# A change to a kernel

A Trainium2 kernel in Tile for eight cores. Each change is traced through the code before it is run; then its result is given, and at the end why.

## The inputs

From the reference program:

~~~python
D_MODEL = 1024
BATCH = 1
SEQ = 128
DEPTH = 1
DEC_BATCH = 1
DEC_SEQ = 1024
PAST_LEN = 128
GRID_W = 64
N_HEADS = 4
QK_DIM = 64
V_DIM = 2 * QK_DIM
ATTN_W = N_HEADS * V_DIM
CONV_CH = D_MODEL // 2
DW_WIDTH = 31
D_FF = 2816
FFN_DW_WIDTH = 3
ROPE_THETA = 10000.0
EPS = 1e-6
Q_BLOCK = 128
N_MOD = 6
IN_COLS = 3 * ATTN_W + 2 * CONV_CH + 2 * D_MODEL
kernel_name = 'hybrid_diffattn_conformer_diffusion_step'
_first_inputs = setup_float32
_narrow_inputs = setup_float32
~~~

The reference program's inputs, by name, type and shape, before any split over the cores:

~~~text
x_prompt: bfloat16 [1, 128, 1024]
x_sample: bfloat16 [1, 1024, 1024]
cache_k: bfloat16 [1, 1, 128, 4, 128]
cache_v: bfloat16 [1, 1, 128, 4, 128]
c: bfloat16 [1, 1024]
c_ctx: bfloat16 [1024]
w_ada: bfloat16 [1, 1024, 6144]
b_ada: bfloat16 [1, 6144]
w_norm1: bfloat16 [1, 1024]
w_in: bfloat16 [1, 1024, 4608]
lambda_q1: bfloat16 [1, 64]
lambda_k1: bfloat16 [1, 64]
lambda_q2: bfloat16 [1, 64]
lambda_k2: bfloat16 [1, 64]
w_head_norm: bfloat16 [1, 128]
w_attn_proj: bfloat16 [1, 512, 1024]
w_conv_dw: bfloat16 [1, 31, 512]
conv_ln_g: bfloat16 [1, 512]
conv_ln_b: bfloat16 [1, 512]
w_conv_proj: bfloat16 [1, 512, 1024]
w_out: bfloat16 [1, 1024, 1024]
w_norm2: bfloat16 [1, 1024]
w_up: bfloat16 [1, 1024, 5632]
w_ffn_dw: bfloat16 [1, 3, 5632]
w_down: bfloat16 [1, 2816, 1024]
w_final_norm: bfloat16 [1024]
~~~

## The kernel

This version passes the check below. Parts that the changes do not touch are left out, as marked.

~~~python
import numpy as np
import concourse.bass as bass
import concourse.tile as tile
from concourse import mybir
from concourse.libnrt import PhysicalAddress, logical_to_physical_core_id
from concourse.kernels.custom_comms.operand import get_peer_info
F32 = mybir.dt.float32
F16 = mybir.dt.float16
BF16 = mybir.dt.bfloat16
I32 = mybir.dt.int32
ACT = mybir.ActivationFunctionType
ALU = mybir.AluOpType
AX = mybir.AxisListType
EN = mybir.EngineType
NCORE = 8
P = 128
D = 1024
KD = 8
H = 4
FF = 2816
NFB = 22
INC = 4608
EPS = 1e-6
RG = [list(range(NCORE))]
def input_shard_spec():
    return {}
def _rope_tables():
    T = 1024
    rows = T // 64
    row = np.repeat(np.arange(rows, dtype=np.float32), 64)
    col = np.tile(np.arange(64, dtype=np.float32), rows)
# ... lines 32 to 40 left out
def _consts():
    m = np.zeros((P, P), np.float32)
    for p in range(P):
        m[p ^ 16, p] = 1.0
    return m
def _core_consts():
    m = np.zeros((8, P, 8), np.float32)
    for r in range(8):
        m[r, :, 4] = float(r > 0)
        m[r, :, 5] = float(r < 7)
    return m.reshape(8 * P, 8)
def _to_rank(arm, r):
    log = arm.logical - arm.logical % 8 + r
    dst = PhysicalAddress.from_phys(logical_to_physical_core_id(log, arm.node_id_4), node_id=arm.pa.node_id)
    return dst, get_peer_info(arm.pa, dst)
def _from_ranks(arm):
    n = 0
    for r in range(8):
        src, _ = _to_rank(arm, r)
        n += bin(get_peer_info(src, arm.pa).peer_dma_mask).count("1")
    return n
def kernel(tc, ins, outs):
# ... lines 63 to 66 left out
    y_p, y_s, new_k, new_v = outs
# ... lines 68 to 72 left out
    with contextlib.ExitStack() as es:
# ... lines 74 to 85 left out
        def bank(dt=F32, n=None, name="pb"):
            return ps.tile([P, n or (512 if dt == F32 else 1024)], dt, tag="pb", name=name)
        def bank2(dt=F32, name="S"):
            return psA.tile([P, 1024 if dt == F32 else 2048], dt, tag="S", name=name)
        M = tc.manual_schedule(engines={EN.PE, EN.Activation, EN.DVE, EN.Pool, EN.SP})
        M.__enter__()
        vec1 = sE.tile([49, P], BF16, name="vec1")
        vec2 = sE.tile([P, P], BF16, name="vec2")
        vec3 = sE.tile([P, P], BF16, name="vec3")
# ... lines 95 to 100 left out
        wz = sE.tile([P, 512], BF16, name="wz")
        nc.vector.memset(wz[:], 0.0)
        epst = sb.tile([P, 1], F32, name="epst")
        nc.vector.memset(epst[:], EPS)
        dum = sb.tile([P, 4], F32, name="dum")
# ... lines 106 to 108 left out
        pid = nc.partition_id()
# ... lines 110 to 113 left out
        def wdma(out, in_):
            d = nc.sync.dma_start(out=out, in_=in_)
            if len(wq) >= 3:
                tc.add_manual_dep(d.ins, wq[-3].ins.name, mybir.DependencyInfo(mybir.DependencyClass.Sync, mybir.DependencyReason.DATA), reason="short DMA queue")
            wq.append(d)
            return d
        wa1_t = wp.tile([P, 4096], BF16, tag="w", name="wa1")
        wa1 = wa1_t[:, 0:2048].rearrange("p (k c) -> p k c", k=KD)
        wdma(wa1, w_ada.rearrange("(k p) c -> p k c", p=P)[:, :, bass.ds(pid * 256, 256)])
        xt = sE.tile([P, D], BF16, name="xt")
        nc.sync.dma_start(out=xt[:], in_=xs[bass.ds(pid * 128, 128), :])
        ba = sb.tile([1, 768], BF16, name="ba")
        nc.scalar.dma_start(out=ba[:, 0:256], in_=b_ada[:, bass.ds(pid * 256, 256)])
        xp = sE.tile([16, D], BF16, name="xp")
        nc.scalar.dma_start(out=xp[:], in_=xpr[bass.ds(pid * 16, 16), :])
        def wload(src):
            k = src.shape[0] // P
            t = wp.tile([P, 4096], BF16, tag="w", name="wt")
            v = t[:, 0:k * src.shape[1]].rearrange("p (k c) -> p k c", k=k)
            s = src.rearrange("(k p) c -> p k c", p=P)
            for i in range(2):
                wdma(v[:, i * k // 2:(i + 1) * k // 2, :], s[:, i * k // 2:(i + 1) * k // 2, :])
            return v
        W = {}
        def wmain(nm):
            c0 = {"q": 0, "k": 512, "v": 1024, "u0": 1536, "u1": 2048, "g0": 2560, "g1": 3072, "g2": 3584, "g3": 4096}[nm]
            W[nm] = wload(w_in[:, c0:c0 + 512])
        nc.sync.dma_start(out=vec2[0:124, :], in_=cdw)
        rotf = sE.tile([P, P], F32, name="rotf")
        nc.sync.dma_start(out=rotf[:], in_=const_d[:, :])
        rope = sE.tile([P, 2, P], F32, name="rope")
        nc.sync.dma_start(out=rope[:].rearrange("p a b -> p (a b)"), in_=rope_d[bass.ds(pid * 128, 128), :])
        xh = sE.tile([60, D], BF16, name="xh")
# ... lines 147 to 154 left out
        corec = sb.tile([P, 8], F32, name="corec")
        nc.sync.dma_start(out=corec[:], in_=core_d[bass.ds(pid * 128, 128), :])
        ck = sE.tile([P, 512], BF16, name="ck")
        nc.sync.dma_start(out=ck[:], in_=ins["cache_k"][0, 0].rearrange("t h d -> t (h d)"))
        cvv = sA.tile([P, 512], BF16, name="cvv")
        nc.sync.dma_start(out=cvv[:], in_=ins["cache_v"][0, 0].rearrange("t h d -> t (h d)"))
        lamt = sE.tile([P, 4, 64], BF16, name="lamt")
# ... lines 162 to 165 left out
        idb = sb.tile([P, P], BF16, name="idb")
        onesb = sb.tile([P, P], BF16, name="onesb")
        nc.gpsimd.memset(onesb[:], 1.0)
        nc.gpsimd.affine_select(out=idb[:], in_=onesb[:], pattern=[[-1, P]], compare_op=ALU.is_equal, fill=0.0, base=0, channel_multiplier=1)
        one2 = sb.tile([1, 2], BF16, name="one2")
        nc.vector.memset(one2[:], 1.0)
        ssx = sb.tile([P, 3], F32, name="ssx")
        nc.vector.memset(ssx[:], 1.0)
        onesk = sb.tile([P, P], BF16, name="onesk")
        nc.vector.memset(onesk[:], 1.0 / 1024)
        ones5 = sb.tile([P, P], F16, name="ones5")
        nc.vector.memset(ones5[:], 1.0 / 512)
        ones5b = sb.tile([P, P], BF16, name="ones5b")
        nc.vector.memset(ones5b[:], 1.0 / 512)
        id16 = sb.tile([P, P], F16, name="id16")
        nc.vector.tensor_copy(out=id16[:], in_=idb[:])
        eye16 = sb.tile([16, 16], F32, name="eye16")
        nc.vector.tensor_copy(out=eye16[:], in_=idb[0:16, 0:16])
        mhalf = sb.tile([P, 1], F32, name="mhalf")
        nc.vector.memset(mhalf[:], -0.5)
        def newton(x, shape, pool, nm):
            y = pool.tile(shape, F32, name=nm + "y")
            t = pool.tile(shape, F32, name=nm + "t")
            xm = pool.tile(shape, F32, name=nm + "m")
            nc.vector.tensor_scalar(out=y[:].bitcast(I32), in0=x.bitcast(I32), scalar1=-0.5, scalar2=1597463007.0, op0=ALU.mult, op1=ALU.add)
            nc.vector.tensor_scalar(out=xm[:], in0=x, scalar1=-0.5, scalar2=None, op0=ALU.mult)
            for _ in range(2):
                nc.vector.tensor_tensor(t[:], y[:], xm[:], op=ALU.mult)
                nc.vector.tensor_tensor(t[:], t[:], y[:], op=ALU.mult)
                nc.vector.scalar_tensor_tensor(y[:], t[:], 1.5, y[:], op0=ALU.add, op1=ALU.mult)
            return y
        def rsq(out, x, eps):
            if eps:
                nc.vector.tensor_scalar(out=out, in0=x, scalar1=eps, scalar2=None, op0=ALU.add)
                x = out
            nc.gpsimd.tensor_tensor(out, x, mhalf[0:out.shape[0], :].to_broadcast([out.shape[0], out.shape[-1]]), op=ALU.pow)
        def ada(wa, bslice, n):
            mp = bank()
            for k in range(KD):
                nc.tensor.matmul(mp[0:2, 0:n], lhsT=sc[:, k, :], rhs=wa[:, k, :], start=(k == 0), stop=False)
            nc.tensor.matmul(mp[0:2, 0:n], lhsT=one2[:], rhs=bslice, start=False, stop=True)
            return mp
        def warm(n):
            wb = bank()
            for i in range(n):
                nc.tensor.matmul(wb[:], lhsT=wz[:, 0:P], rhs=wz[:], start=True, stop=True)
        def modT(src, nch):
            mps = bank()
            for c in range(nch):
                nc.tensor.matmul(mps[:, c * 16:c * 16 + 16], lhsT=src[:, c * P:(c + 1) * P], rhs=eye16[:], start=True, stop=True)
            return mps
        all2 = sA.tile([16, 512], F32, name="all2")
        mine2 = sA.tile([2, 512], F32, name="mine2")
        vT = sb.tile([P, 49], F32, name="vT")
        cT = vT[:, 0:16]
        wn1, wn2, wfn = vT[:, 16:24], vT[:, 24:32], vT[:, 32:40]
        hn = vT[:, 48:49]
        junk_t = sE.tile([P, 4, P], F32, tag="t1", name="junk")
        junk = junk_t[:].rearrange("p a b -> p (a b)").bitcast(BF16)
        junk2_t = sE.tile([P, 4, P], F32, tag="t2", name="junk2")
        junk2 = junk2_t[:].rearrange("p a b -> p (a b)").bitcast(BF16)
        xn = sE.tile([P, D], F16, tag="xn", name="xn")
        xpn = sE.tile([16, D], F16, name="xpn")
        qz = sA.tile([P, 2, H, 144], F16, name="qz")
        with tc.collective(replica_groups=RG, shared_outs=[all2[:]], sems=1) as cc:
            warm(6)
            tp = bank(BF16)
            nc.tensor.transpose(tp[:, 0:24], vec1[0:24, :], idb[0:24, 0:24])
            nc.vector.tensor_copy(out=vT[:, 0:24], in_=tp[:, 0:24])
            tcn = sb.tile([P, 16], F32, name="tcn")
            nc.scalar.activation(tcn[:], cT, ACT.Tanh, scale=0.5)
            sc2 = sb.tile([P, 16], F32, name="sc2")
            nc.vector.scalar_tensor_tensor(sc2[:], tcn[:], 1.0, cT, op0=ALU.add, op1=ALU.mult)
            sc = sb.tile([P, KD, 2], F16, name="sc")
            nc.vector.tensor_scalar(out=sc[:].rearrange("p k j -> p j k"), in0=sc2[:].rearrange("p (j k) -> p j k", j=2),
                                    scalar1=0.5, scalar2=None, op0=ALU.mult)
            warm(4)
            mp1 = ada(wa1, ba[:, 0:256], 256)
            sent = nc.vector.tensor_copy(out=mine2[:, 0:256], in_=mp1[0:2, 0:256])
            tc.add_manual_dep(hold1.ins, sent.ins.name, mybir.DependencyInfo(mybir.DependencyClass.Sync, mybir.DependencyReason.DATA), reason="exchange first")
            inc = cc.remote_dma_broadcast_einops(all2[:, 0:256], mine2[:, 0:256], remote_sem=cc.sems[0], repeat="R p f -> S (R p) f")
            cc.wait_inc(cc.sems[0], inc, acquire=[all2[:, 0:256]])
        nc.scalar.activation(junk, xt[:], ACT.Square, accum_out=ssx[:, 0:1])
        nc.scalar.activation(junk2[0:16, :], xp[:], ACT.Square, accum_out=ssx[0:16, 1:2])
# ... lines 250 to 253 left out
        nc.scalar.dma_start(out=vec3[:], in_=fdw[0:128, :])
        nc.scalar.dma_start(out=ba[:, 256:768], in_=b_ada[:, bass.ds(pid * 512 + 2048, 512)])
        rx = sb.tile([P, 3], F32, name="rx")
        for j in range(2):
            rsq(rx[:, j:j + 1], ssx[:, j:j + 1], D * EPS)
            src, dst, n = ((xt, xn, P), (xp, xpn, 16))[j]
            for hf in range(2):
                fs = slice(hf * 512, hf * 512 + 512)
                nc.vector.tensor_scalar(out=dst[:, fs], in0=src[:, fs], scalar1=rx[0:n, j:j + 1], scalar2=32.0, op0=ALU.mult, op1=ALU.mult)
        nc.gpsimd.memset(qz[64:128, 0, :, :], 0.0)
        nc.gpsimd.memset(qz[0:64, 1, :, :], 0.0)
        warm(5)
        xnT = sE.tile([P, KD, 144], F16, name="xnT")
        xnTp = [bank(F16) for _ in range(2)]
        for kk in range(KD):
            nc.tensor.transpose(xnTp[kk // 4][:, kk % 4 * 144:kk % 4 * 144 + 128], xn[:, kk * P:(kk + 1) * P], id16[:])
        warm(2)
        for kk in range(KD):
            nc.tensor.transpose(xnTp[kk // 4][:, kk % 4 * 144 + 128:kk % 4 * 144 + 144], xpn[:, kk * P:(kk + 1) * P], id16[0:16, 0:16])
        nc.vector.tensor_copy(out=xnT[:, 0:4, :], in_=xnTp[0][:, 0:576].rearrange("p (k t) -> p k t", k=4))
        nc.scalar.copy(xnT[:, 4:8, :], xnTp[1][:, 0:576].rearrange("p (k t) -> p k t", k=4))
        diags = {}
        def mkdiag(blk):
            diag = wk.tile([P, 31, P], BF16, tag="diag", bufs=3, name="diag")
            for a, b in ((0, 11), (11, 21), (21, 31)):
                nc.gpsimd.affine_select(out=diag[:, a:b, :], in_=cvwv[:, blk, a:b].unsqueeze(2).to_broadcast([P, b - a, P]),
                                        pattern=[[0, b - a], [-1, P]], compare_op=ALU.is_equal, fill=0.0, base=0, channel_multiplier=1)
            diags[blk] = diag
        warm(2)
        rotm = sA.tile([P, P], F16, name="rotm")
        nc.vector.tensor_copy(out=rotm[:], in_=rotf[:])
        m1p = modT(all2, 2)
        mod1 = sb.tile([P, 2, 8, 2], F32, name="mod1")
        nc.vector.tensor_copy(out=mod1[:].rearrange("p a (r c) j -> p c (a r) j", c=2), in_=m1p[:, 0:32].rearrange("p (c r j) -> p c r j", c=2, r=8))
        A1 = sb.tile([P, 8, 2], F32, name="A1")
        nc.vector.scalar_tensor_tensor(A1[:], mod1[:, 1, :, :], 1.0, wn1.unsqueeze(2).to_broadcast([P, 8, 2]), op0=ALU.add, op1=ALU.mult)
        warm(3)
        h1T = sA.tile([P, KD, 144], F16, name="h1T")
        h1U = sA.tile([P, KD, 204], F16, name="h1U")
        hp_ = sE.tile([P, KD, 16], F32, name="hp_")
        nc.gpsimd.tensor_tensor(hp_[:], xnT[:, :, 128:144], A1[:, :, 1].unsqueeze(2).to_broadcast([P, KD, 16]), op=ALU.mult)
        nc.gpsimd.tensor_tensor(h1T[:, :, 128:144], hp_[:], mod1[:, 0, :, 1].unsqueeze(2).to_broadcast([P, KD, 16]), op=ALU.add)
        for kk in range(KD):
            if kk in (2, 5, 7):
                nc.scalar.activation(h1T[:, kk, 0:128], xnT[:, kk, 0:128], ACT.Identity, scale=A1[:, kk, 0:1], bias=mod1[:, 0, kk, 0:1])
            else:
                nc.vector.tensor_scalar(out=h1T[:, kk, 0:128], in0=xnT[:, kk, 0:128], scalar1=A1[:, kk, 0:1], scalar2=mod1[:, 0, kk, 0:1],
# ... lines 301 to 303 left out
        tpc = bank(BF16)
        nc.tensor.transpose(tpc[:, 0:124], vec2[0:124, :], idb[0:124, 0:124])
        cvwb = sA.tile([P, 124], BF16, name="cvwb")
        cvwv = cvwb[:].rearrange("p (j b) -> p b j", b=4)
        def proj(w, c, h, dst):
            for kk in range(KD):
                nc.tensor.matmul(dst, lhsT=w[:, kk, c * P:(c + 1) * P], rhs=h[:, kk, :], start=(kk == 0), stop=(kk == KD - 1))
        kmsg = sA.tile([P, 576], F16, name="kmsg")
        vmsg = sA.tile([P, 512], F16, name="vmsg")
        vpm = sA.tile([16, 512], F16, name="vpm")
        cosb = rope[:, 0, :].unsqueeze(1).to_broadcast([P, 4, P])
        sinb = rope[:, 1, :].unsqueeze(1).to_broadcast([P, 4, P])
        def qk(nm, filler=None):
            scl = 0.125 if nm == "q" else 1.0
            pre = sE.tile([P, 4, P], F16, tag="pre", name="pre")
            t1 = sE.tile([P, 4, P], F32, tag="t1", name="t1")
            t2 = sE.tile([P, 4, P], F32, tag="t2", name="t2")
            o2 = kmsg[:, 512:576].rearrange("p (h t) -> p h t", h=H)
            for hp in range(2):
# ... lines 323 to 326 left out
                pv = pt[:, 0:288].rearrange("p (b t) -> p b t", b=2)
                nc.scalar.activation(pre[:, hs, :], pv[:, :, 0:128], ACT.Copy, scale=scl)
                if nm == "k":
                    nc.scalar.activation(o2[:, hs, :], pv[:, :, 128:144], ACT.Copy, scale=scl)
                else:
                    for br in range(2):
                        rr = slice(br * 64, br * 64 + 64)
                        nc.scalar.activation(qz[rr, br, hs, 128:144], pv[rr, :, 128:144], ACT.Copy, scale=scl)
                nc.vector.scalar_tensor_tensor(t1[:, hs, :], pv[:, :, 0:128], scl, cosb[:, 0:2, :], op0=ALU.mult, op1=ALU.mult)
            for hp in range(2):
# ... lines 337 to 349 left out
        kva = sA.tile([P, NCORE, 576], F16, name="kva")
        vva = sA.tile([P, NCORE, 512], F16, name="vva")
        vpa = sA.tile([P, 512], F16, name="vpa")
        with tc.collective(replica_groups=RG, shared_outs=[kva[:], vva[:], vpa[:]], sems=3) as cc:
            vt = bank()
            def vpart(a, b):
                for kk in range(a, b):
                    nc.tensor.matmul(vt[:], lhsT=h1T[:, kk, 0:128], rhs=W["v"][:, kk, :], start=(kk == 0), stop=(kk == KD - 1))
            ksent = qk("k", lambda hp: vpart(0, 1) if hp == 0 else vpart(1, 3))
            tc.add_manual_dep(wq[hold3].ins, ksent.ins.name, mybir.DependencyInfo(mybir.DependencyClass.Sync, mybir.DependencyReason.DATA), reason="exchange first")
            i1 = cc.remote_dma_broadcast_einops(kva[:], kmsg[:], remote_sem=cc.sems[0], repeat="R p f -> S p R f")
            vpart(3, 8)
            kready = nc.scalar.copy(vmsg[:], vt[:])
            i3 = cc.remote_dma_broadcast_einops(vva[:], vmsg[:], remote_sem=cc.sems[2], repeat="R p f -> S p R f")
            nc.vector.tensor_scalar(out=cvwb[:], in0=tpc[:, 0:124], scalar1=0.5, scalar2=None, op0=ALU.mult)
            nc.vector.tensor_copy(out=h1U[:, :, 15:143], in_=h1T[:, :, 0:128])
            nc.vector.tensor_copy(out=h1U[:, :, 173:189], in_=h1T[:, :, 128:144])
            xhn = sE.tile([60, D], F16, name="xhn")
            nc.vector.tensor_scalar(out=xhn[:], in0=xh[:], scalar1=rx[0:60, 2:3], scalar2=32.0, op0=ALU.mult, op1=ALU.mult)
            vt2 = bank()
            for kk in range(KD):
                nc.tensor.matmul(vt2[0:16, :], lhsT=h1T[:, kk, 128:144], rhs=W["v"][:, kk, :], start=(kk == 0), stop=(kk == KD - 1))
            nc.scalar.copy(vpm[:], vt2[0:16, :])
            i2 = cc.remote_dma_broadcast_einops(vpa[:], vpm[:], remote_sem=cc.sems[1], repeat="R p f -> S (R p) f")
            cc.wait_inc(cc.sems[0], i1, acquire=[kva[:]])
            cc.wait_inc(cc.sems[2], i3, acquire=[vva[:]])
            cc.wait_inc(cc.sems[1], i2, acquire=[vpa[:]])
        mkdiag(0)
        mkdiag(1)
        xhT = sE.tile([P, 480], F16, name="xhT")
        xhTp = bank(F16)
        for kk in range(KD):
            nc.tensor.transpose(xhTp[:, kk * 60:kk * 60 + 60], xhn[:, kk * P:(kk + 1) * P], id16[0:60, 0:60])
        nc.scalar.copy(xhT[:], xhTp[:, 0:480])
        hm_t = sE.tile([P, 4, P], F32, name="hm")
        hm = hm_t[:].rearrange("p a b -> p (a b)")[:, 0:480].rearrange("p (k j t) -> p k j t", k=KD, j=2)
# ... lines 386 to 391 left out
        lp = sE.tile([P, 2, 64], F32, name="lp")
        nc.vector.tensor_tensor(lp[:], lamt[:].rearrange("p (a b) c -> p a b c", b=2)[:, :, 0, :],
                                lamt[:].rearrange("p (a b) c -> p a b c", b=2)[:, :, 1, :], op=ALU.mult)
        ls = sb.tile([P, 2], F32, name="ls")
        nc.vector.tensor_reduce(ls[:], lp[:], axis=AX.X, op=ALU.add)
        le = sb.tile([P, 2], F32, name="le")
        nc.scalar.activation(le[:], ls[:], ACT.Exp)
        nlam = sb.tile([P, 1], F32, name="nlam")
        nc.vector.scalar_tensor_tensor(nlam[:], le[:, 1:2], -0.2, le[:, 0:1], op0=ALU.add, op1=ALU.subtract)
        ckT = sA.tile([P, 512], BF16, name="ckT")
        tpk = bank(BF16)
        for h in range(H):
            nc.tensor.transpose(tpk[:, h * P:(h + 1) * P], ck[:, h * P:(h + 1) * P], idb[:])
        nc.scalar.copy(ckT[:], tpk[:, 0:512])
        xT = sb.tile([P, KD, 144], BF16, name="xT")
        def xT_tr(g):
            t = bank(BF16)
            for k in range(4):
                kk = g * 4 + k
                nc.tensor.transpose(t[:, k * 144:k * 144 + 128], xt[:, kk * P:(kk + 1) * P], idb[:])
                nc.tensor.transpose(t[:, k * 144 + 128:k * 144 + 144], xp[:, kk * P:(kk + 1) * P], idb[0:16, 0:16])
            nc.scalar.copy(xT[:, g * 4:(g + 1) * 4, :], t[:, 0:576].rearrange("p (k t) -> p k t", k=4))
        hold2 = len(wq)
        wmain("u0")
        tc.add_manual_dep(wq[hold2].ins, kready.ins.name, mybir.DependencyInfo(mybir.DependencyClass.Sync, mybir.DependencyReason.DATA), reason="exchange first")
        wmain("g0")
        wa2 = wload(w_ada[:, bass.ds(pid * 512 + 2048, 512)])
        wmain("g1")
        wmain("g2")
        wmain("g3")
        qk("q", xT_tr)
        tp2 = bank(BF16)
        nc.tensor.transpose(tp2[:, 0:128], vec2[:], idb[:])
        nc.tensor.transpose(tp2[:, 128:256], vec3[:], idb[:])
        nc.tensor.transpose(tp2[:, 256:305], vec1[0:49, :], idb[0:49, 0:49])
        nc.vector.tensor_copy(out=vT[:, 24:49], in_=tp2[:, 280:305])
        fwv = sb.tile([P, 132], F32, name="fwv")
        nc.vector.tensor_copy(out=fwv[:, 0:128], in_=tp2[:, 128:256])
        nc.vector.tensor_copy(out=fwv[:, 128:132], in_=tp2[:, 124:128])
        hn8 = sb.tile([P, 1], F32, name="hn8")
        nc.vector.tensor_scalar(out=hn8[:], in0=hn, scalar1=0.8, scalar2=None, op0=ALU.mult)
        lnh = sb.tile([P, 8], F32, name="lnh")
        nc.vector.tensor_scalar(out=lnh[:], in0=vT[:, 40:48], scalar1=0.5, scalar2=None, op0=ALU.mult)
        sC = sA.tile([P, 8, P], F32, name="sC")
        mxC = sb.tile([P, 8], F32, name="mxC")
        for g in range(2):
            scp = bank()
            for i in range(4):
                h, br = (g * 4 + i) // 2, i % 2
                nc.tensor.matmul(scp[:, i * P:(i + 1) * P], lhsT=qz[:, br, h, 0:128], rhs=ckT[:, h * P:(h + 1) * P], start=True, stop=True)
            nc.scalar.copy(sC[:, g * 4:g * 4 + 4, :].rearrange("p a b -> p (a b)"), scp[:])
            nc.vector.tensor_reduce(mxC[:, g * 4:g * 4 + 4], sC[:, g * 4:g * 4 + 4, :], axis=AX.X, op=ALU.max)
        sEc.__exit__(None, None, None)
        es_t = tc.sbuf_pool(name="sT", bufs=1, reuse_waits="tile")
        sT = es_t.__enter__()
        glu = sA.tile([P, 4, 204], BF16, name="glu")
        thu = {}
        def u_gate(hp):
            u2 = bank()
            for b in range(2):
                proj(W["u1"], hp * 2 + b, h1U, u2[:, b * 204:(b + 1) * 204])
            th = sA.tile([P, 408], F16, name="th%d" % hp)
            nc.scalar.activation(th[:], u2[:, 0:408], ACT.Tanh, scale=0.5)
            thu[hp] = th
        st = {}
        oS = sA.tile([P, 5, P], F32, name="oS")
        r1s = sb.tile([P, 5], F32, name="r1s")
        kpv = kva[:, :, 512:576].rearrange("p r (h t) -> p r h t", h=H)
        def combine(h, s1, s2, p1, p2, out):
            cf = wk.tile([P, 2], F32, tag="cf", name="cf")
            nc.vector.reciprocal(r1s[:, h:h + 1], s1)
            nc.vector.reciprocal(cf[:, 0:1], s2)
            nc.vector.scalar_tensor_tensor(cf[:, 1:2], s1, cf[:, 0:1], nlam[:], op0=ALU.mult, op1=ALU.mult)
            nc.vector.scalar_tensor_tensor(out, p2, cf[:, 1:2], p1, op0=ALU.mult, op1=ALU.add)
        def prompt_scores():
# ... lines 467 to 471 left out
            nmx = sb.tile([P, 2], F32, name="pnmx")
            nc.vector.tensor_reduce(nmx[:], sp[:, 0:256].rearrange("p (b t) -> p b t", b=2), axis=AX.X, op=ALU.max, negate=True)
            pp = sA.tile([P, 2, P], F32, name="ppr")
            sm = sb.tile([P, 2], F32, name="psm")
            for br in range(2):
                nc.scalar.activation(pp[:, br, :], sp[:, br * 128:br * 128 + 128], ACT.Exp, bias=nmx[:, br:br + 1], accum_out=sm[:, br:br + 1])
            return pp, sm
        def prompt_comb(pp, sm):
            ap_ = sA.tile([P, P], BF16, name="ap_")
            combine(0, sm[:, 0:1], sm[:, 1:2], pp[:, 0, :], pp[:, 1, :], ap_[:])
            st["ap"] = ap_
        def prompt_tr():
            ap_ = st["ap"]
            apt = bank(BF16)
            nc.tensor.transpose(apt[:, 0:P], ap_[:], idb[:])
            apT = sA.tile([P, P], BF16, name="apT")
            nc.scalar.copy(apT[:], apt[:, 0:P])
            st["apT"] = apT
        def prompt_av():
            apT = st["apT"]
            opp = bank(name="opp")
            for h in range(H):
                nc.tensor.matmul(opp[h * 32:(h + 1) * 32, 0:P], lhsT=apT[:, h * 32:(h + 1) * 32], rhs=vpa[:, h * P:(h + 1) * P],
                                 start=True, stop=True, tile_position=(0, h * 32))
            nc.scalar.copy(oS[:, 0, :], opp[:, 0:P])
        def scores(h, br):
            q_l = qz[:, br, h, 0:128]
            S = bank2()
# ... lines 500 to 502 left out
            mx = wk.tile([P, 4], F32, tag="mx", name="mx")
            nc.vector.tensor_reduce(mx[:, 1:2], S[:], axis=AX.X, op=ALU.max)
            nc.vector.tensor_scalar(out=mx[:, 2:3], in0=mx[:, 1:2], scalar1=mxC[:, i:i + 1], scalar2=-1.0, op0=ALU.max, op1=ALU.mult)
            pr = sT.tile([P, 1152], F32, tag="pr%d" % br, bufs=2 - br, name="pr")
            sm = wk.tile([P, 3], F32, tag="sm%d" % br, name="sm")
            nc.scalar.activation(pr[:, 0:1024], S[:], ACT.Exp, bias=mx[:, 2:3], accum_out=sm[:, 0:1])
            nc.scalar.activation(pr[:, 1024:1152], sC[:, i, :], ACT.Exp, bias=mx[:, 2:3], accum_out=sm[:, 1:2])
            st[h, br] = (pr, sm)
        def comb(h):
            aa = sT.tile([P, 1152], BF16, tag="aa", name="aa")
            (p1, s1), (p2, s2) = st[h, 0], st[h, 1]
            for sm in (s1, s2):
                nc.vector.tensor_tensor(sm[:, 2:3], sm[:, 0:1], sm[:, 1:2], op=ALU.add)
            combine(1 + h, s1[:, 2:3], s2[:, 2:3], p1[:], p2[:], aa[:])
            st["aa", h] = aa
        def tr(h):
            aa = st["aa", h]
            aT = sT.tile([P, 1152], BF16, tag="aT", bufs=2, name="aT")
            for (c0, c1) in ((0, 5), (5, 9)):
                at = bank(BF16)
                for c in range(c0, c1):
                    nc.tensor.transpose(at[:, (c - c0) * P:(c - c0 + 1) * P], aa[:, c * P:(c + 1) * P], idb[:])
                nc.scalar.copy(aT[:, c0 * P:c1 * P], at[:, 0:(c1 - c0) * P])
            st["aT", h] = aT
        def avm(h):
            aT = st["aT", h]
            op_ = bank(name="opsum")
            for c in range(9):
                rhs = vva[:, c, h * P:(h + 1) * P] if c < 8 else cvv[:, h * P:(h + 1) * P]
                nc.tensor.matmul(op_[:, 0:P], lhsT=aT[:, c * P:(c + 1) * P], rhs=rhs, start=(c == 0), stop=(c == 8))
            nc.scalar.copy(oS[:, 1 + h, :], op_[:, 0:P])
        tg = sb.tile([P, 16, 144], F16, name="tg")
        def gates(g):
            for gi in range(g * 4, g * 4 + 4, 2):
                gp = bank()
                for b in range(2):
                    proj(W["g%d" % g], (gi + b) % 4, h1T, gp[:, b * 144:(b + 1) * 144])
                nc.scalar.activation(tg[:, gi:gi + 2, :].rearrange("p a b -> p (a b)"), gp[:, 0:288], ACT.Tanh, scale=0.5)
        def u_lin(hp):
            u1 = bank()
            for b in range(2):
                proj(W["u0"], hp * 2 + b, h1U, u1[:, b * 204:(b + 1) * 204])
            nc.vector.scalar_tensor_tensor(glu[:, hp * 2:hp * 2 + 2, :].rearrange("p a b -> p (a b)"), thu[hp][:], 1.0, u1[:, 0:408],
                                           op0=ALU.add, op1=ALU.mult)
            for (d0, mcol) in ((0, 4), (143, 5), (158, 4), (189, 5)):
                nc.gpsimd.tensor_scalar(out=glu[:, hp * 2:hp * 2 + 2, d0:d0 + 15], in0=glu[:, hp * 2:hp * 2 + 2, d0:d0 + 15],
                                        scalar1=corec[:, mcol:mcol + 1], scalar2=None, op0=ALU.mult)
        cv = sA.tile([P, 4, 144], F16, name="cv")
        def conv(blk):
            cp = bank()
            for j in range(31):
                nc.tensor.matmul(cp[:, 0:174], lhsT=diags[blk][:, j, :], rhs=glu[:, blk, j:j + 174], start=(j == 0), stop=(j == 30))
            nc.scalar.copy(cv[:, blk, 0:128], cp[:, 0:128])
            nc.scalar.copy(cv[:, blk, 128:144], cp[:, 158:174])
        cd = sA.tile([P, 4, 144], F32, name="cd")
        cvs = sA.tile([P, 4, 144], BF16, name="cvs")
        def ln_mean():
            mu = bank()
            for blk in range(4):
                nc.tensor.matmul(mu[:, 0:144], lhsT=ones5[:], rhs=cv[:, blk, :], start=(blk == 0), stop=(blk == 3))
            nc.vector.tensor_tensor(cd[:], cv[:], mu[:, 0:144].unsqueeze(1).to_broadcast([P, 4, 144]), op=ALU.subtract)
            csq = sA.tile([P, 4, 144], BF16, name="csq")
            nc.scalar.activation(csq[:], cd[:], ACT.Square)
            return csq
        def ln_var(csq):
            va = bank()
            for blk in range(4):
                nc.tensor.matmul(va[:, 0:144], lhsT=ones5b[:], rhs=csq[:, blk, :], start=(blk == 0), stop=(blk == 3))
            vas = sA.tile([P, 144], F32, name="vas")
            nc.scalar.activation(vas[:], va[:, 0:144], ACT.Identity, bias=epst[:])
            rl = newton(vas[:], [P, 144], sA, "rl")
            nc.vector.tensor_tensor(cd[:], cd[:], rl[:].unsqueeze(1).to_broadcast([P, 4, 144]), op=ALU.mult)
            tz = sA.tile([P, 4, 144], F16, name="tz")
            for blk in range(4):
                nc.scalar.activation(tz[:, blk, :], cd[:, blk, :], ACT.Tanh, scale=lnh[:, blk:blk + 1], bias=lnh[:, 4 + blk:5 + blk])
            for blk in range(4):
                nc.vector.tensor_scalar(out=cd[:, blk, :], in0=cd[:, blk, :], scalar1=lnh[:, blk:blk + 1], scalar2=lnh[:, 4 + blk:5 + blk], op0=ALU.mult, op1=ALU.add)
            nc.vector.scalar_tensor_tensor(cvs[:], tz[:], 1.0, cd[:], op0=ALU.add, op1=ALU.mult)
        wcp = wload(ins["w_conv_proj"][0])
        wap = wload(ins["w_attn_proj"][0])
        m2 = sA.tile([P, KD, 144], BF16, name="m2")
        def conv_proj():
            for gi in range(0, 8, 2):
                cp = bank()
                for b in range(2):
                    for k in range(4):
                        nc.tensor.matmul(cp[:, b * 144:(b + 1) * 144], lhsT=wcp[:, k, (gi + b) * P:(gi + b + 1) * P], rhs=cvs[:, k, :],
                                         start=(k == 0), stop=(k == 3))
                nc.vector.scalar_tensor_tensor(m2[:, gi:gi + 2, :].rearrange("p a b -> p (a b)"), tg[:, 8 + gi:10 + gi, :].rearrange("p a b -> p (a b)"), 1.0,
                                               cp[:, 0:288], op0=ALU.add, op1=ALU.mult)
        def ada2():
            with tc.collective(replica_groups=RG, shared_outs=[all2[:]], sems=1) as cc:
                mp2 = ada(wa2, ba[:, 256:768], 512)
                nc.vector.tensor_copy(out=mine2[:], in_=mp2[0:2, :])
                inc = cc.remote_dma_broadcast_einops(all2[:], mine2[:], remote_sem=cc.sems[0], repeat="R p f -> S (R p) f")
                cc.wait_inc(cc.sems[0], inc, acquire=[all2[:]])
        mod2 = sb.tile([P, 4, 8, 2], F32, name="mod2")
        A2 = sb.tile([P, 8, 2], F32, name="A2")
        G1 = sb.tile([P, 8, 2], F32, name="G1")
        halm = sb.tile([P, 2, 8, 4], F32, name="halm")
        def ada2_vec():
            m2p = modT(all2, 4)
            nc.vector.tensor_copy(out=mod2[:].rearrange("p a (r c) j -> p c (a r) j", c=4), in_=m2p[:, 0:64].rearrange("p (c r j) -> p c r j", c=4, r=8))
            nc.vector.scalar_tensor_tensor(A2[:], mod2[:, 2, :, :], 1.0, wn2.unsqueeze(2).to_broadcast([P, 8, 2]), op0=ALU.add, op1=ALU.mult)
            nc.vector.tensor_scalar(out=G1[:], in0=mod2[:, 0, :, :], scalar1=0.5, scalar2=None, op0=ALU.mult)
            for i, src in enumerate((A2[:], mod2[:, 1, :, :])):
                nc.vector.tensor_tensor(halm[:, i, :, :].rearrange("p k (j s) -> p k j s", j=2), src.unsqueeze(3).to_broadcast([P, 8, 2, 2]),
                                        corec[:, 4:6].unsqueeze(1).unsqueeze(1).to_broadcast([P, 8, 2, 2]), op=ALU.mult)
        on = sA.tile([P, 5, P], BF16, name="on")
        def onorm(a, b):
            n = b - a
            nm = "n%d" % a
            def t(shape, name):
                return sA.tile(shape, F32, name=name + nm)
            om = t([P, n], "om")
            nc.vector.tensor_reduce(om[:], oS[:, a:b, :], axis=AX.X, op=ALU.max, apply_absolute_value=True)
            oi = t([P, n], "oi")
            nc.vector.tensor_scalar(out=oi[:], in0=om[:], scalar1=1e-15, scalar2=None, op0=ALU.max)
            nc.vector.reciprocal(oi[:], oi[:])
            on0 = t([P, n, P], "on0")
            nc.vector.tensor_tensor(on0[:], oS[:, a:b, :], oi[:].unsqueeze(2).to_broadcast([P, n, P]), op=ALU.mult)
# ... lines 624 to 626 left out
            nc.vector.tensor_tensor(om[:], om[:], r1s[:, a:b], op=ALU.mult)
            nc.vector.tensor_scalar(out=om[:], in0=om[:], scalar1=1e-15, scalar2=None, op0=ALU.max)
            im = t([P, n], "im")
            nc.vector.reciprocal(im[:], om[:])
            oe = t([P, 2, n], "oe")
            nc.vector.scalar_tensor_tensor(oe[:, 0, :], im[:], EPS, im[:], op0=ALU.mult, op1=ALU.mult)
            nc.vector.scalar_tensor_tensor(oe[:, 0, :], oss[:], 1.0 / P, oe[:, 0, :], op0=ALU.mult, op1=ALU.add)
            nc.vector.tensor_scalar(out=oe[:, 1, :], in0=oss[:], scalar1=1e-30, scalar2=None, op0=ALU.max)
            orq = t([P, 2, n], "orq")
            rsq(orq[:].rearrange("p a b -> p (a b)"), oe[:].rearrange("p a b -> p (a b)"), 0.0)
# ... lines 637 to 686 left out
        oT = sb.tile([P, H, 144], BF16, name="oT")
        ot = bank(BF16)
        for h in range(5):
            nc.tensor.transpose(ot[:, h * P:(h + 1) * P], on[:, h, :], idb[:])
        nc.vector.tensor_scalar(out=oT[:, :, 0:128], in0=ot[:, 128:640].rearrange("p (h t) -> p h t", h=H), scalar1=hn8[:], scalar2=None, op0=ALU.mult)
        nc.vector.tensor_scalar(out=oT[:, :, 128:144], in0=ot[:, 0:128].rearrange("p (h t) -> p h t", h=H)[:, :, 16:32], scalar1=hn8[:],
                                scalar2=None, op0=ALU.mult)
        wo = [wload(ins["w_out"][0][:, i * 512:(i + 1) * 512]) for i in range(2)]
        mT = sb.tile([P, KD, 144], BF16, name="mT")
        for gi in range(0, 8, 2):
# ... lines 697 to 701 left out
            m1 = wk.tile([P, 288], F32, tag="m1", name="m1")
            nc.vector.scalar_tensor_tensor(m1[:], tg[:, gi:2 + gi, :].rearrange("p a b -> p (a b)"), 1.0, ap2[:, 0:288], op0=ALU.add, op1=ALU.mult)
            nc.vector.tensor_tensor(mT[:, gi:gi + 2, :].rearrange("p a b -> p (a b)"), m1[:], m2[:, gi:gi + 2, :].rearrange("p a b -> p (a b)"), op=ALU.add)
        nc.scalar.activation(dum[:, 1:2], epst[:], ACT.Sqrt)
        M.__exit__(None, None, None)
        nkp = bank(F16)
        kpc = sA.tile([P, H, P], F16, name="kpc")
# ... lines 709 to 711 left out
        nk = sA.tile([P, 512], BF16, name="nk")
        nc.scalar.copy(nk[:], nkp[:, 0:512])
        nv = sA.tile([P, 512], BF16, name="nv")
        nc.gpsimd.tensor_copy(out=nv[:], in_=vpa[:])
        nc.scalar.dma_start(out=new_k[0, 0].rearrange("t h d -> t (h d)"), in_=nk[:])
        nc.scalar.dma_start(out=new_v[0, 0].rearrange("t h d -> t (h d)"), in_=nv[:])
        es_t.__exit__(None, None, None)
        sAc.__exit__(None, None, None)
        wkA.__exit__(None, None, None)
        psAc.__exit__(None, None, None)
        psc.__exit__(None, None, None)
        ps5 = es.enter_context(tc.psum_pool(name="ps5", bufs=8, reuse_waits="tile"))
        def bank(dt=F32, n=None, name="pc"):
            return ps5.tile([P, n or (512 if dt == F32 else 1024)], dt, tag="pc", name=name)
        wk = es.enter_context(tc.sbuf_pool(name="wkB", bufs=5, reuse_waits="tile"))
        sB = es.enter_context(tc.sbuf_pool(name="sB", bufs=1, reuse_waits="tile"))
        x1 = sB.tile([P, KD, 144], F32, name="x1")
        sq1 = sB.tile([P, KD, 144], BF16, name="sq1")
        he = sB.tile([P, 4, KD], F32, name="he")
        hall = sB.tile([P, NCORE, 32], F32, name="hall")
        h2T = sB.tile([P, KD, 148], BF16, name="h2T")
        hcc = es.enter_context(contextlib.ExitStack())
        cc = hcc.enter_context(tc.collective(replica_groups=RG, shared_outs=[hall[:]], sems=1))
        for gi in range(0, 8, 2):
            pt = bank()
            for b in range(2):
                blk = gi + b
                for kk in range(KD):
                    nc.tensor.matmul(pt[:, b * 144:(b + 1) * 144], lhsT=wo[blk // 4][:, kk, (blk % 4) * P:(blk % 4 + 1) * P], rhs=mT[:, kk, :],
                                     start=(kk == 0), stop=(kk == KD - 1))
            for b in range(2):
                blk = gi + b
                for j, (lo, hi) in enumerate(((0, 128), (128, 144))):
                    nc.vector.scalar_tensor_tensor(x1[:, blk, lo:hi], pt[:, b * 144 + lo:b * 144 + hi], G1[:, blk, j:j + 1], xT[:, blk, lo:hi],
                                                   op0=ALU.mult, op1=ALU.add)
            nc.scalar.activation(sq1[:, gi:gi + 2, :], x1[:, gi:gi + 2, :], ACT.Square)
        nc.vector.tensor_copy(out=he[:, 0:2, :].rearrange("p j k -> p k j"), in_=x1[:, :, 0:128:127])
        nc.vector.tensor_copy(out=he[:, 2:4, :].rearrange("p j k -> p k j"), in_=x1[:, :, 128:144:15])
        s2 = bank()
        for kk in range(KD):
            nc.tensor.matmul(s2[:, 0:144], lhsT=onesk[:], rhs=sq1[:, kk, :], start=(kk == 0), stop=(kk == KD - 1))
        r2 = sb.tile([P, 144], F32, name="r2")
        r2s = sb.tile([P, 144], F32, name="r2s")
        nc.scalar.activation(r2s[:], s2[:, 0:144], ACT.Sqrt, bias=epst[:])
        nc.scalar.activation(dum[:, 2:3], r2s[:, 0:1], ACT.Silu)
        r2e = sb.tile([P, 4], F32, name="r2e")
        nc.vector.reciprocal(r2e[:, 0:2], r2s[:, 0:128:127])
        nc.vector.reciprocal(r2e[:, 2:4], r2s[:, 128:144:15])
        hen = sB.tile([P, 4, KD], F32, name="hen")
        hsent = nc.vector.tensor_tensor(hen[:], he[:], r2e[:].unsqueeze(2).to_broadcast([P, 4, KD]), op=ALU.mult)
        inc = cc.remote_dma_broadcast_einops(hall[:], hen[:].rearrange("p j k -> p (j k)"), remote_sem=cc.sems[0], repeat="R p f -> S p R f")
        nc.vector.reciprocal(r2[:], r2s[:])
        hx = sB.tile([P, KD, 144], F32, name="hx")
        r2b = r2[:].unsqueeze(1).to_broadcast([P, 2, 144])
        for g in range(4):
            nc.vector.tensor_tensor(hx[:, g * 2:g * 2 + 2, :], x1[:, g * 2:g * 2 + 2, :], r2b, op=ALU.mult)
        for kk in range(KD):
            if kk < 5:
                nc.scalar.activation(h2T[:, kk, 1:129], hx[:, kk, 0:128], ACT.Identity, scale=A2[:, kk, 0:1], bias=mod2[:, 1, kk, 0:1])
            else:
                nc.vector.tensor_scalar(out=h2T[:, kk, 1:129], in0=hx[:, kk, 0:128], scalar1=A2[:, kk, 0:1], scalar2=mod2[:, 1, kk, 0:1],
                                        op0=ALU.mult, op1=ALU.add)
        hpx = sb.tile([P, KD, 16], F32, name="hpx")
        nc.vector.tensor_tensor(hpx[:], hx[:, :, 128:144], A2[:, :, 1].unsqueeze(2).to_broadcast([P, KD, 16]), op=ALU.mult)
        nc.vector.tensor_tensor(h2T[:, :, 131:147], hpx[:], mod2[:, 1, :, 1].unsqueeze(2).to_broadcast([P, KD, 16]), op=ALU.add)
        cc.wait_inc(cc.sems[0], inc, acquire=[hall[:]])
        hcc.close()
        hs = sB.tile([P, KD, 4], F32, name="hs")
        for i, (nb, j) in enumerate(((lm, 1), (rm, 0), (lm, 3), (rm, 2))):
            nc.vector.tensor_tensor(hs[:, :, i], hall[:, bass.ds(nb, 1), j * 8:(j + 1) * 8].rearrange("p r k -> p (r k)"), halm[:, 0, :, i], op=ALU.mult)
        nc.vector.tensor_tensor(h2T[:, :, 0:130:129], hs[:, :, 0:2], halm[:, 1, :, 0:2], op=ALU.add)
        nc.vector.tensor_tensor(h2T[:, :, 130:148:17], hs[:, :, 2:4], halm[:, 1, :, 2:4], op=ALU.add)
        w_up = ins["w_up"][0]
        w_dn = ins["w_down"][0]
        act = sB.tile([P, NFB, 144], BF16, name="act")
        GRP = 2
        for g in range(NFB // GRP):
            wu_t = wp.tile([P, 4096], BF16, tag="w", name="wu")
            wu = wu_t[:].rearrange("p (k c) -> p k c", k=KD)
            for half in range(2):
                d = wdma(out=wu[:, :, half * 256:(half + 1) * 256],
                         in_=w_up[:, half * FF + g * 256:half * FF + (g + 1) * 256].rearrange("(k p) c -> p k c", p=P))
                if g == 7 and half == 0:
                    tc.add_manual_dep(d.ins, hsent.ins.name, mybir.DependencyInfo(mybir.DependencyClass.Sync, mybir.DependencyReason.DATA), reason="exchange first")
            cvd = wk.tile([P, 2, 2, 146], F32, tag="cvd", name="cvd")
            for half in range(2):
                up = bank()
                for b in range(GRP):
                    for kk in range(KD):
                        nc.tensor.matmul(up[:, b * 148:(b + 1) * 148], lhsT=wu[:, kk, half * 256 + b * P:half * 256 + (b + 1) * P], rhs=h2T[:, kk, :],
                                         start=(kk == 0), stop=(kk == KD - 1))
                for b in range(GRP):
                    blk = half * NFB + g * GRP + b
                    o = cvd[:, half, b, :]
                    nc.scalar.activation(o, up[:, b * 148 + 1:b * 148 + 147], ACT.Copy, scale=fwv[:, 44 + blk:45 + blk])
                    nc.vector.scalar_tensor_tensor(o, up[:, b * 148:b * 148 + 146], fwv[:, blk:blk + 1], o, op0=ALU.mult, op1=ALU.add)
                    nc.vector.scalar_tensor_tensor(o, up[:, b * 148 + 2:b * 148 + 148], fwv[:, 88 + blk:89 + blk], o, op0=ALU.mult, op1=ALU.add)
            si = wk.tile([P, 2, 146], F32, tag="si", name="si")
            nc.scalar.activation(si[:], cvd[:, 0, :, :], ACT.Silu)
            nc.gpsimd.tensor_tensor(act[:, g * 2:g * 2 + 2, 0:128], si[:, :, 0:128], cvd[:, 1, :, 0:128], op=ALU.mult)
            nc.gpsimd.tensor_tensor(act[:, g * 2:g * 2 + 2, 128:144], si[:, :, 130:146], cvd[:, 1, :, 130:146], op=ALU.mult)
        wd = []
        for i in range(6):
            k0 = i * 4
            k1 = min(NFB, k0 + 4)
            wd.append(wload(w_dn[k0 * P:k1 * P, :]))
        x2w = sB.tile([P, KD, 144], BF16, name="x2w")
        sq2 = sB.tile([P, KD, 144], BF16, name="sq2")
        for bp in range(4):
            dp = bank(name="dp")
            for b in range(2):
                blk = bp * 2 + b
                for k in range(NFB):
                    nc.tensor.matmul(dp[:, b * 144:(b + 1) * 144], lhsT=wd[k // 4][:, k % 4, blk * P:(blk + 1) * P], rhs=act[:, k, :],
                                     start=(k == 0), stop=(k == NFB - 1))
            for b in range(2):
                blk = bp * 2 + b
                for j, (lo, hi) in enumerate(((0, 128), (128, 144))):
                    nc.vector.scalar_tensor_tensor(x1[:, blk, lo:hi], dp[:, b * 144 + lo:b * 144 + hi], mod2[:, 3, blk, j:j + 1], x1[:, blk, lo:hi],
                                                   op0=ALU.mult, op1=ALU.add)
                nc.scalar.activation(sq2[:, blk, :], x1[:, blk, :], ACT.Square)
                nc.scalar.activation(x2w[:, blk, :], x1[:, blk, :], ACT.Copy, scale=wfn[:, blk:blk + 1])
        s3 = bank()
        for kk in range(KD):
            nc.tensor.matmul(s3[:, 0:1], lhsT=sq2[:, kk, 0:128], rhs=onesk[:, 0:1], start=(kk == 0), stop=(kk == KD - 1))
        for kk in range(KD):
            nc.tensor.matmul(s3[0:16, 1:2], lhsT=sq2[:, kk, 128:144], rhs=onesk[:, 0:1], start=(kk == 0), stop=(kk == KD - 1))
        r3 = sb.tile([P, 2], F32, name="r3")
        nc.scalar.activation(r3[:, 0:1], s3[:, 0:1], ACT.Sqrt, bias=epst[:])
        nc.scalar.activation(r3[0:16, 1:2], s3[0:16, 1:2], ACT.Sqrt, bias=epst[0:16, :])
        nc.vector.reciprocal(r3[:, 0:1], r3[:, 0:1])
        nc.vector.reciprocal(r3[0:16, 1:2], r3[0:16, 1:2])
        yt = bank(BF16)
        yt2 = bank(BF16)
        for kk in range(KD):
            nc.tensor.transpose(yt[:, kk * P:(kk + 1) * P], x2w[:, kk, 0:128], idb[:])
            nc.tensor.transpose(yt2[0:16, kk * P:(kk + 1) * P], x2w[:, kk, 128:144], idb[:])
        ym = sB.tile([P, D], BF16, name="ym")
        ypm = sB.tile([16, D], BF16, name="ypm")
        nc.vector.tensor_scalar(out=ym[:], in0=yt[:], scalar1=r3[:, 0:1], scalar2=None, op0=ALU.mult)
        nc.vector.tensor_scalar(out=ypm[:], in0=yt2[0:16, :], scalar1=r3[0:16, 1:2], scalar2=None, op0=ALU.mult)
        ya = sB.tile([P, NCORE, D], BF16, name="ya")
        ypa = sB.tile([P, D], BF16, name="ypa")
        with tc.collective(replica_groups=RG, shared_outs=[ya[:], ypa[:]], sems=2) as cc:
            for arm in tc.SwitchCoreId(engines=[EN.Pool, EN.SP, EN.Activation], n=128):
                r = arm.logical % 8
                dst, peer = _to_rank(arm, 0)
                cc.remote_dma(ypa[r * 16:(r + 1) * 16, :], ypm[:], remote_sem=cc.sems[1], pid=peer.peer_pid, routing_id=peer.peer_routing_id,
                              dma_engine_mask=peer.peer_dma_mask)
                cc.remote_dma(ya[:, r, :], ym[:], remote_sem=cc.sems[0], pid=peer.peer_pid, routing_id=peer.peer_routing_id,
                              dma_engine_mask=peer.peer_dma_mask)
                if r == 0:
                    n = _from_ranks(arm)
                    cc.wait_inc(cc.sems[1], n, acquire=[ypa[:]])
                    cc.wait_inc(cc.sems[0], n, acquire=[ya[:]])
                    nc.scalar.dma_start(out=y_p[0], in_=ypa[:])
                    nc.sync.dma_start(out=y_s[0].rearrange("(r p) d -> p r d", p=P), in_=ya[:])
~~~

## The check

Each version is built for the chip and then run in the instruction-level simulator with its race detector on. The run must end, and the outputs must be finite and agree with the reference within bounds. A version can fail by a data race, a semaphore race, a deadlock, NaN or inf, wrong values, a read of memory that it has not written, or a refusal by the build. The simulator fills memory that was never written with NaN and refuses most reads of bytes that still belong to an earlier tile. Tile gives a tile its slot at its first write; tiles of one tag take their slots in the order in which the code first writes them, while other ready work may be reordered; a deadlock over slots is found when the kernel is built.

## Change 1, to the kernel above

~~~diff
--- before.py
+++ after.py
@@ -817,7 +817,16 @@
             wd.append(wload(w_dn[k0 * P:k1 * P, :]))
         x2w = sB.tile([P, KD, 144], BF16, name="x2w")
         sq2 = sB.tile([P, KD, 144], BF16, name="sq2")
-        for bp in range(4):
+        ym = sB.tile([P, D + 2], BF16, name="ym")
+        ypm = sB.tile([16, D + 2], BF16, name="ypm")
+        ya = sB.tile([P, NCORE, D + 2], BF16, name="ya")
+        ypa = sB.tile([P, D + 2], BF16, name="ypa")
+        nc.scalar.activation(dum[:, 3:4], si[:, 0, 0:1], ACT.Sqrt, scale=0.0, bias=epst[:])
+        cc = es.enter_context(tc.collective(replica_groups=RG, shared_outs=[ya[:], ypa[:]], sems=3))
+        def to_rank0(arm, out, in_, sem):
+            _, peer = _to_rank(arm, 0)
+            cc.remote_dma(out.bitcast(I32), in_.bitcast(I32), remote_sem=cc.sems[sem], pid=peer.peer_pid, routing_id=peer.peer_routing_id, dma_engine_mask=peer.peer_dma_mask)
+        def down(bp):
             dp = bank(name="dp")
             for b in range(2):
                 blk = bp * 2 + b
@@ -829,8 +838,21 @@
                 for j, (lo, hi) in enumerate(((0, 128), (128, 144))):
                     nc.vector.scalar_tensor_tensor(x1[:, blk, lo:hi], dp[:, b * 144 + lo:b * 144 + hi], mod2[:, 3, blk, j:j + 1], x1[:, blk, lo:hi],
                                                    op0=ALU.mult, op1=ALU.add)
+                nc.scalar.activation(x2w[:, blk, :], x1[:, blk, :], ACT.Copy, scale=wfn[:, blk:blk + 1])
                 nc.scalar.activation(sq2[:, blk, :], x1[:, blk, :], ACT.Square)
-                nc.scalar.activation(x2w[:, blk, :], x1[:, blk, :], ACT.Copy, scale=wfn[:, blk:blk + 1])
+        def rows(hf):
+            yt = bank(BF16)
+            for kk in range(hf * 4, hf * 4 + 4):
+                nc.tensor.transpose(yt[:, (kk % 4) * P:(kk % 4 + 1) * P], x2w[:, kk, 0:128], idb[:])
+            nc.vector.tensor_copy(out=ym[:, hf * 512:hf * 512 + 512], in_=yt[:, 0:512])
+        down(0)
+        down(1)
+        down(2)
+        rows(0)
+        for arm in tc.SwitchCoreId(engines=[EN.Pool], n=128):
+            to_rank0(arm, ya[:, arm.logical % 8, 0:512], ym[:, 0:512], 0)
+        down(3)
+        rows(1)
         s3 = bank()
         for kk in range(KD):
             nc.tensor.matmul(s3[:, 0:1], lhsT=sq2[:, kk, 0:128], rhs=onesk[:, 0:1], start=(kk == 0), stop=(kk == KD - 1))
@@ -839,30 +861,25 @@
         r3 = sb.tile([P, 2], F32, name="r3")
         nc.scalar.activation(r3[:, 0:1], s3[:, 0:1], ACT.Sqrt, bias=epst[:])
         nc.scalar.activation(r3[0:16, 1:2], s3[0:16, 1:2], ACT.Sqrt, bias=epst[0:16, :])
-        nc.vector.reciprocal(r3[:, 0:1], r3[:, 0:1])
-        nc.vector.reciprocal(r3[0:16, 1:2], r3[0:16, 1:2])
-        yt = bank(BF16)
+        nc.vector.reciprocal(ym[:, D:D + 2].bitcast(F32), r3[:, 0:1])
+        nc.vector.reciprocal(ypm[:, D:D + 2].bitcast(F32), r3[0:16, 1:2])
         yt2 = bank(BF16)
         for kk in range(KD):
-            nc.tensor.transpose(yt[:, kk * P:(kk + 1) * P], x2w[:, kk, 0:128], idb[:])
             nc.tensor.transpose(yt2[0:16, kk * P:(kk + 1) * P], x2w[:, kk, 128:144], idb[:])
-        ym = sB.tile([P, D], BF16, name="ym")
-        ypm = sB.tile([16, D], BF16, name="ypm")
-        nc.vector.tensor_scalar(out=ym[:], in0=yt[:], scalar1=r3[:, 0:1], scalar2=None, op0=ALU.mult)
-        nc.vector.tensor_scalar(out=ypm[:], in0=yt2[0:16, :], scalar1=r3[0:16, 1:2], scalar2=None, op0=ALU.mult)
-        ya = sB.tile([P, NCORE, D], BF16, name="ya")
-        ypa = sB.tile([P, D], BF16, name="ypa")
-        with tc.collective(replica_groups=RG, shared_outs=[ya[:], ypa[:]], sems=2) as cc:
-            for arm in tc.SwitchCoreId(engines=[EN.Pool, EN.SP, EN.Activation], n=128):
-                r = arm.logical % 8
-                dst, peer = _to_rank(arm, 0)
-                cc.remote_dma(ypa[r * 16:(r + 1) * 16, :], ypm[:], remote_sem=cc.sems[1], pid=peer.peer_pid, routing_id=peer.peer_routing_id,
-                              dma_engine_mask=peer.peer_dma_mask)
-                cc.remote_dma(ya[:, r, :], ym[:], remote_sem=cc.sems[0], pid=peer.peer_pid, routing_id=peer.peer_routing_id,
-                              dma_engine_mask=peer.peer_dma_mask)
-                if r == 0:
-                    n = _from_ranks(arm)
-                    cc.wait_inc(cc.sems[1], n, acquire=[ypa[:]])
-                    cc.wait_inc(cc.sems[0], n, acquire=[ya[:]])
-                    nc.scalar.dma_start(out=y_p[0], in_=ypa[:])
-                    nc.sync.dma_start(out=y_s[0].rearrange("(r p) d -> p r d", p=P), in_=ya[:])
+        nc.scalar.copy(ypm[:, 0:D], yt2[0:16, :])
+        yo = [sB.tile([P, D], BF16, name="yo%d" % r) for r in range(NCORE)]
+        ypo = sB.tile([P, D], BF16, name="ypo")
+        for arm in tc.SwitchCoreId(engines=[EN.Pool, EN.SP, EN.Activation, EN.DVE], n=128):
+            r = arm.logical % 8
+            to_rank0(arm, ya[:, r, 512:D + 2], ym[:, 512:D + 2], 1)
+            to_rank0(arm, ypa[r * 16:(r + 1) * 16, :], ypm[:], 2)
+            if r == 0:
+                n = _from_ranks(arm)
+                cc.wait_inc(cc.sems[0], n, acquire=[ya[:]])
+                cc.wait_inc(cc.sems[1], n, acquire=[ya[:]])
+                cc.wait_inc(cc.sems[2], n, acquire=[ypa[:]])
+                for c in range(NCORE):
+                    nc.vector.tensor_scalar(out=yo[c][:], in0=ya[:, c, 0:D], scalar1=ya[:, c, D:D + 2].bitcast(F32), scalar2=None, op0=ALU.mult)
+                    nc.sync.dma_start(out=y_s[0, c * P:(c + 1) * P, :], in_=yo[c][:])
+                nc.scalar.activation(ypo[:], ypa[:, 0:D], ACT.Copy, scale=ypa[:, D:D + 2].bitcast(F32))
+                nc.scalar.dma_start(out=y_p[0], in_=ypo[:])
~~~

### Trace

1. The diff, hunk by hunk.
 - Hunk 1: `ym`, `ypm`, `ya`, `ypa` move above the down projection and widen from 1024 to 1026 bf16 columns. A dummy `Sqrt` writes `dum[:, 3:4]`. The collective opens on `es` with three semaphores. `to_rank0` sends I32 views. The loop body becomes `down(bp)`.
 - Hunk 2: the `x2w` copy moves ahead of the `sq2` square. `rows(hf)` transposes four blocks into one `pc` bank and copies them into half of `ym`. The order is `down(0..2)`, `rows(0)`, a Pool-only switch sending `ym[:, 0:512]` on semaphore 0, `down(3)`, `rows(1)`.
 - Hunk 3: the reciprocals go into the last two bf16 columns of `ym` and `ypm`, viewed as F32. `ypm` takes the unscaled transposes. Eight `yo` tiles and `ypo` are new. The second switch adds DVE, sends two more pieces on semaphores 1 and 2, and rank 0 scales after three waits.

2. SBUF space. Per partition, `sB` gains 16 KiB for `yo`, 2 KiB for `ypo`, and a few dozen bytes from the widening. The rest of `sB` comes to about 47 KiB: `x1` 4608, `hx` 4608, `act` 6336, `ya` 16416, and smaller tiles. The new total is about 65 KiB, beside `wkB` with five `cvd` of 2336 and five `si` of 1168, about 17 KiB. Against this, `sA`, `sT` and the earlier wk pool are closed by now: three `diag` of 7936, `kva` 9216, `vva` 8192, three `pr` of 4608, and many more. The replaced region held about as much or more. The exact total needs pool lines that are left out, but no overflow is visible.

3. Views and alignment. `ym` has rows of 1026*2 = 2052 bytes, divisible by 4. `ym[:, 0:512]` becomes 256 words and `ym[:, 512:1026]` 257 words starting at byte 1024. In `ya`, core r starts at 2052*r: 0, 2052, and 14364 for r = 7, all multiples of 4. The scale sits at 2052*r + 2048, also a multiple of 4. The Trainium skill's SBUF page requires a start at a multiple of the element size, and these F32 and I32 views meet it. Source and destination shapes match: [128,256], [128,257], and [16,513] for `ypa[r*16:(r+1)*16, :]`. Does I32 lose the bf16 data? Both sides have one dtype, so there is no cast and the bytes travel unchanged.

4. Is every sent byte written? For `ym`, `rows(0)` writes 0:512, `rows(1)` writes 512:1024, and the reciprocal writes 1024:1026 on 128 partitions. For `ypm`, `nc.scalar.copy(ypm[:, 0:D], yt2[0:16, :])` and the reciprocal cover all 16 rows. `r3[:, 0:1]` and `r3[0:16, 1:2]` are written by the two `Sqrt` activations before the reciprocals read them. On rank 0, eight sources fill `ya[:, 0..7, :]` in two pieces each, and eight blocks of 16 rows fill `ypa`. No hole remains.

5. Does `rows` read blocks too early? `down(0)` writes `x2w` blocks 0,1; `down(1)` 2,3; `down(2)` 4,5; `down(3)` 6,7. `rows(0)` reads kk = 0..3, already written; `rows(1)` reads 4..7, after `down(3)`. Target columns are `(kk % 4) * P`, giving 0,128,256,384 in both calls, and the copy takes `yt[:, 0:512]` to the correct half. The `s3` sums read all eight `sq2` blocks after `down(3)`.

6. PSUM. A bf16 tile of 1024 columns is 2048 bytes, one bank, and `ps5` has eight. Live together are at most a `dp` or two, `yt`, `s3` and `yt2`. Each `yt` is a separate tile, so its transposes cannot clear an open `dp` accumulation. The two 144-column groups inside one `dp` still run in succession. `s3` runs its two groups in succession as well, and a first matmul clears bits, not data, so column 0 survives.

7. Dummy activation. `si` is the last tile of the g = 10 trip, shape [128,2,146], so `si[:, 0, 0:1]` is a written [128,1] operand. With scale 0.0 the result is sqrt(EPS). Its input is finite, and `dum` has four columns, so column 3 exists. The later `Square` and `Copy` are elementwise. Nothing reads column 3.

8. Semaphores. Each sender puts exactly one transfer on each of sems 0, 1 and 2. `n = _from_ranks(arm)` adds the mask bits of all eight sources, the amount one transfer per source brings. Rank 0 waits n on semaphore 0, n on 1, n on 2. Could late pieces satisfy an early wait? Pieces on `ya` use separate semaphores, 0 for columns 0:512 and 1 for 512:1026, so no wait mixes them. The old form had two semaphores and two waits; the new form has one more of each. Counts agree.

9. Does the first `acquire=[ya[:]]`, which names the whole tile while semaphore 1 pieces may still arrive, let a read through? The readers of `ya` stand after the second acquire, which also names the whole tile, so the reads depend on both waits. `ypa` is read only after its own acquire on semaphore 2. The internals of the acquire are not printed; the order of the calls is sound.

10. Local source hazards. The first send reads `ym[:, 0:512]` while `rows(1)` writes 512:1024 and the reciprocal writes 1024:1026. These bytes are disjoint. No later write touches 0:512. `ya` and `yo` are separate tiles, so rank 0's scaling overwrites no arriving data.

11. Hang. The first switch holds only Pool, whose instruction needs `rows(0)`, which in turn needs the first two `down` calls and no remote data of the new collective. The receiver's readiness needs `ya` and `ypa` space from pools already closed, while `hcc.close()` ends the previous collective before the w_up loop. All eight ranks send without waiting for data; only r = 0 waits for data. No cycle closes. The new collective is pushed on `es` after `sB`, so it closes before that pool.

12. New operands in the arm. `tensor_scalar` on DVE reads bf16 `ya[:, c, 0:D]` with an F32 [128,1] pointer scalar, and the Trainium skill's VectorE page allows a scalar of its own dtype. Its output is SBUF bf16. `activation` Copy with a pointer scale is the form `x2w` already uses. DVE is in the switch's engine list, as are SP and Activation for the stores. `y_s[0, c*P:(c+1)*P, :]` is [128,1024], matching `yo[c]`; c = 0, 3, 7 give rows 0, 384, 896. Across the 16 arms with r = 0, each `yo` is named again, yet a core executes one arm.

13. Values. Old: transposed bf16 times the F32 reciprocal, rounded to bf16. New: bf16 transpose copied, then the same product on rank 0. `ypo` uses row t of `ypa`, whose scale came from the same row of the same core. The reciprocal stays F32 in two bf16 slots, so no precision is lost.

14. Weighing. No certain fault was met. The riskiest new access is the read of `ya[:, c, 0:D]`, fed by two transfers per core, closed by the two waits `cc.wait_inc(cc.sems[0], n, acquire=[ya[:]])` and `cc.wait_inc(cc.sems[1], n, acquire=[ya[:]])`. Remaining doubt lies in first writes of `yo` inside an arm and in the double acquire. The forecast is a pass.

Verdict before the run: it passes the check (chance of passing: 75 in 100).

### Result

The version passed the check.

## Why change 1 passed

A near version produced NaN or inf:

~~~text
concourse.bass_interp.WorkerFailure: Worker process crashed during simulation: 2 (exit code 1), 8 (exit code 1)
Worker 2 raised bass_rust.NonfiniteError: ym_2218 has 2 nan elements, 0.0030398832684824903%
(The other workers' errors are in this exception's `raised`, and on stderr.)
~~~

From that version to this one:

~~~diff
--- before.py
+++ after.py
@@ -826,5 +826,5 @@
         def to_rank0(arm, out, in_, sem):
             _, peer = _to_rank(arm, 0)
-            cc.remote_dma(out, in_, remote_sem=cc.sems[sem], pid=peer.peer_pid, routing_id=peer.peer_routing_id, dma_engine_mask=peer.peer_dma_mask)
+            cc.remote_dma(out.bitcast(I32), in_.bitcast(I32), remote_sem=cc.sems[sem], pid=peer.peer_pid, routing_id=peer.peer_routing_id, dma_engine_mask=peer.peer_dma_mask)
         def down(bp):
             dp = bank(name="dp")
~~~

The riskiest place is the reciprocal carried inside a bf16 tile. `nc.vector.reciprocal(ym[:, D:D + 2].bitcast(F32), r3[:, 0:1])` stores 4 bytes over two bf16 columns. Read as bf16, the high half of a finite F32 is an ordinary number, but the low half is bare mantissa bits, and some patterns spell a bf16 NaN.

In the near version `cc.remote_dma(out, in_, ...)` sent bf16 views. Worker 2 reported `ym_2218 has 2 nan elements, 0.0030398832684824903%`, and 2 / 0.000030398832684824903 = 65792 = 128 * 514. That is the size of `ym[:, 512:D + 2]`, the piece holding the reciprocal; the 2 elements are likely low halves of two partitions. Worker 8's own message is not shown.

The passing version sends `out.bitcast(I32), in_.bitcast(I32)`: 257 words per partition, the same bytes, with no floating reading. Rank 0 then takes `ya[:, c, 0:D]` as bf16 and `ya[:, c, D:D + 2].bitcast(F32)` as the scale, so the halves are never used as bf16.

The rule, that the simulator tests a transfer's operand for finiteness in its own dtype, is inferred from the message, whose element count fits the bf16 view, and from the one line that differs. Both ends share a dtype, so no cast occurs, and the bytes would be equal on a chip (not run).

The trace in hindsight. Step 3 came nearest: it asked whether I32 loses data and closed it rightly with "the bytes travel unchanged". It did not say why the I32 view is needed, and step 14 named the two-transfer read of `ya` as the riskiest access instead. Step 13's "stays F32 in two bf16 slots" stated the layout without its NaN risk. Step 2 rested on left-out pool lines, and its sum of about 65 KiB recounts to 67244 bytes. The pass settles the doubts over the double acquire and the first writes of `yo` inside an arm, in the simulator; `cc.wait_inc` only declares counts, and the later reads of `ya` wait for both.

To carry over. When a change packs an F32 value into columns of a bf16 tile, check that each later transfer or read of those columns views them as 4-byte words, since the halves can spell bf16 NaNs.
